# A change to a kernel

A Trainium2 kernel in Tile. Each change is traced through the code before it is run; then its result is given, and at the end why.

## The inputs

From the reference program:

~~~python
D_MODEL = 1024
BATCH = 1
SEQ = 256
DEPTH = 2
HEAD_DIM = 64
GDN_WIDTH = 3 * D_MODEL // 8
CONV_WIDTH = D_MODEL // 4
FOX_WIDTH = D_MODEL - GDN_WIDTH - CONV_WIDTH
MIX_WIDTH = GDN_WIDTH + CONV_WIDTH + FOX_WIDTH
GDN_HEADS = GDN_WIDTH // HEAD_DIM
FOX_HEADS = FOX_WIDTH // HEAD_DIM
GDN_SHORT_CONV = 4
GDN_CHUNK = 64
CONV_KERNEL = 31
FOX_BLOCK = 128
FFN_DENSE = ((8 * D_MODEL // 3 + 127) // 128) * 128
N_EXPERTS = 8
TOP_K = 2
FFN_EXPERT = 7 * D_MODEL // 2
MOE_BLOCK = 128
N_DENSE = (DEPTH + 1) // 2
N_MOE = DEPTH // 2
DEEPNORM_ALPHA = (2 * DEPTH) ** 0.25
DEEPNORM_BETA = (8 * DEPTH) ** -0.25
LN_EPS = 1e-5
NORM_EPS = 1e-6
IN_SIZES = (GDN_WIDTH, GDN_WIDTH, GDN_WIDTH, GDN_HEADS, GDN_HEADS, GDN_WIDTH,
            2 * CONV_WIDTH,
            FOX_WIDTH, FOX_WIDTH, FOX_WIDTH, FOX_HEADS)
IN_COLS = sum(IN_SIZES)
CHUNK = 64
WINDOW = 128
WIN_CHUNKS = WINDOW // CHUNK
BAND = (WIN_CHUNKS + 1) * CHUNK
ATTN_WIDTH = D_MODEL // 2
LRU_WIDTH = D_MODEL
def setup_inputs(seed=0):
    out = dict(first_inputs(seed))
    for name, value in second_inputs(seed + 1).items():
        if name != "x":
            out[name + "_2"] = value
    return out
def setup_inputs(seed=0):
    import zlib
    import numpy as np
    out = dict(_drawn_inputs(seed))
    spreads = {}
    factors = {'gdn_norm_w': 3.478,
     'cnv_dw_b': 3.565,
     'cnv_ln_g': 3.551,
     'cnv_ln_b': 7.442,
     'gate_bias_2': 3.543,
     'attn_sinks_2': 23.894,
     'lru_ba_2': 8.0,
     'lru_bx_2': 4.388,
     'mem_norm_2': 8.0,
     'conv_b_2': 2.873,
     'ffn2_norm_2': 4.315}
    for name, (base, spread) in spreads.items():
        noise = np.random.default_rng([zlib.crc32(name.encode()), seed]).standard_normal(out[name].shape)
        drawn = base * np.exp(spread * noise) if base else spread * noise
        out[name] = jnp.asarray(drawn.astype(out[name].dtype))
    for name, factor in factors.items():
        out[name] = (out[name] * factor).astype(out[name].dtype)
    return out
~~~

## The kernel

This version passes the check below. Parts that the changes do not touch are left out, as marked.

~~~python
import math
from contextlib import ExitStack
import numpy as np
import concourse.bass as bass
import concourse.tile as tile
from concourse import mybir
F32 = mybir.dt.float32
F32R = mybir.dt.float32r
BF16 = mybir.dt.bfloat16
I32 = mybir.dt.int32
AF = mybir.ActivationFunctionType
ALU = mybir.AluOpType
AX = mybir.AxisListType
PSUM = bass.MemoryType.PSUM
T = 256
D = 1024
KD = 8
FF = 2816
KF = 22
FE = 3584
NE = 8
ALPHA = 4.0 ** 0.25
CH = 2048
NEG = -1.0e30
LEVELS = (16, 32)
# ... lines 26 to 28 left out
    same = (j // 64) == (c // 64)
# ... lines 30 to 73 left out
C_OFF, C_ARR = _consts()
C_N = C_OFF["mL"][0]
C_F = (C_ARR.shape[1] - C_N) // 128
MASKS = ("mL", "mA", "mC") + tuple(f"M{b}" for b in LEVELS) + tuple(f"M_same{b}" for b in LEVELS + (64,))
def _cols(v):
    return np.ascontiguousarray(np.asarray(v).reshape(-1, 128).T)
def _params(inp):
    cols, rows = {}, {}
# ... lines 82 to 102 left out
def _pack(d, axis):
    offs, arrs, o = {}, [], 0
    for k, v in d.items():
        n = v.shape[-1]
        offs[k] = (o, n)
        arrs.append(v)
        o += n
    return offs, np.ascontiguousarray(np.concatenate(arrs, axis))
_SHAPES = {
# ... lines 112 to 123 left out
P_N, R_N = _pa.shape[1], _ra.shape[0]
SMALL = {
# ... lines 126 to 128 left out
STREAM = {
# ... lines 130 to 133 left out
RAW = 4
NG2 = 12
CS = 1024
FIRST = 768
NHL = 4
LATE = 1
MORE = 2
AHEAD = 3
FILL = (10, 21, 0, 0, 0)
NU = {'br': 32, 'm': 16, 'w': 18}
PSB = {'mm': 3, 'sm': 2, 'fx': 2, 'st': 1}
QPERM = [0, 4, 1, 5, 2, 6, 3, 7]
class K:
    def __init__(self, tc, nc, a, ctx):
        self.tc, self.nc, self.a, self.ctx = tc, nc, a, ctx
        self.log = {s: [] for s in STREAM}
        self.pos = {s: 0 for s in STREAM}
        self.cur = None
        ep = lambda **kw: ctx.enter_context(tc.tile_pool(**kw))
        self.base = ep(name="base", bufs=1)
        self.wp = ep(name="wp", bufs=1)
        self.pm = ep(name="pm", bufs=1, space=PSUM)
        self.ph = None
        self.more, self.nraw = 0, 0
        self.lazy, self.nlazy, self.pin = None, 0, False
    def act(self, out, in_, func, bias=0.0, scale=1.0, **kw):
        if func == AF.Copy:
            return self.nc.scalar.activation(out, in_, func, scale=scale, **kw)
        return self.nc.scalar.activation(out, in_, func, bias=bias, scale=scale, **kw)
    def tt(self, out, a, b, op):
        return self.nc.vector.tensor_tensor(out=out, in0=a, in1=b, op=op)
    def ts(self, out, a, s1, op0, s2=None, op1=None):
        if op1 is None:
            return self.nc.vector.tensor_scalar(out=out, in0=a, scalar1=s1, scalar2=None, op0=op0)
        return self.nc.vector.tensor_scalar(out=out, in0=a, scalar1=s1, scalar2=s2, op0=op0, op1=op1)
    def stt(self, out, a, s, b, op0, op1):
        return self.nc.vector.scalar_tensor_tensor(out=out, in0=a, scalar=s, in1=b, op0=op0, op1=op1)
    def mm(self, out, l, r, start, stop, **kw):
        return self.nc.tensor.matmul(out, lhsT=l, rhs=r, start=start, stop=stop, skip_group_check=True, **kw)
    def mm3(self, out, lp, rp, start, stop):
        (lh, ll), (rh, rl) = lp, rp
        self.mm(out, lh, rh, start, False)
        self.mm(out, lh, rl, False, False)
        self.mm(out, ll, rh, False, stop)
    def tr(self, out, in_):
        n = in_.shape[0]
        return self.nc.tensor.transpose(out, in_, self.c("ident")[:n, :n])
    def split(self, h, l, src, scale=None):
        if scale is None:
            self.act(h, src, AF.Copy)
            self.tt(l, src, h.bitcast(F32), ALU.subtract)
        else:
            self.act(h, src, AF.Copy, scale=scale)
            self.stt(l, src, scale, h.bitcast(F32), ALU.mult, ALU.subtract)
    def c(self, n):
        o, w = C_OFF[n]
        return self.cst[:, o:o + w]
    def p(self, n, i=None):
        o, w = P_OFF[n]
        return self.pc[:, o:o + w] if i is None else self.pc[:, o + i:o + i + 1]
    def r(self, n):
        o, w = R_OFF[n]
        return self.pr[:, o:o + w]
    def setup(self):
        nc, a = self.nc, self.a
        self.pc = self.base.tile([128, P_N], F32, name="pc")
        self.pr = self.base.tile([128, R_N], F32, name="pr")
        self.cst = self.base.tile([128, C_N], F32, name="cst")
        self.wrt = self.base.tile([128, KD, NE], F32, name="wrt")
        self.ready, self.done, self.once = 0, False, False
    def setup2(self):
# ... lines 205 to 217 left out
        t = self.base.tile([128, len(MASKS), 128], BF16, name="mkb")
        nc.gpsimd.tensor_copy(out=t, in_=f[:, :len(MASKS)])
        self.masks = {n: t[:, i] for i, n in enumerate(MASKS)}
        sel = self.base.tile([128, 512], F32R, name="selt")
# ... lines 222 to 224 left out
    def setup3(self):
# ... lines 226 to 232 left out
        self.identb = self.base.tile([128, 128], BF16, name="identb")
        keep(nc.vector.tensor_copy(out=self.identb, in_=self.c("ident")))
        w = lambda n, m: self.base.tile([128, m], F32, name=n)
# ... lines 236 to 255 left out
    def run_pieces(self, st, pieces, pre=None):
        i = 0
        while i < len(pieces):
# ... lines 259 to 264 left out
            while i < j:
# ... lines 266 to 269 left out
                hi = self.wp.tile([128, CS], F32R, name="hi", tag="hi", bufs=NHL)
                lo = self.wp.tile([128, CS], F32R, name="lo", tag="lo", bufs=NHL)
# ... lines 272 to 282 left out
    def raw(self):
        if self.more:
            self.nraw += 1
            if self.nraw % (RAW + self.more) == 0 or self.nraw % (RAW + self.more) > RAW:
                return self.ph.tile([128, CH], F32, name="raw2", tag="raw2", bufs=self.more)
        return self.wp.tile([128, CH], F32, name="raw", tag="raw", bufs=RAW)
    def load_chunk(self, st, pieces, n):
        off = self.pos[st]
        self.pos[st] += 128 * n
        self.log[st].append((tuple(pieces), off, n))
        raw = self.raw()
        src = self.a[st][off:off + 128 * n].rearrange("(p n) -> p n", p=128)
        self.nc.sync.dma_start(out=raw[:, :n], in_=src)
        return raw
    def bank(self, tag="mm", shape=(2, 256), dt=F32):
        return self.pm.tile([128] + list(shape), dt, name="ps_" + tag, tag=tag, bufs=PSB[tag])
    def sb(self, shape, name, dt=F32, bufs=1):
        return self.ph.tile([128] + list(shape), dt, name=name, tag=name, bufs=bufs)
    def projS(self, st, groups, K_, rhs, evict, korder=None, hook=None, pre=None):
        order = korder or list(range(K_))
        pieces = [(n, ix, k * 128, c0, 128) for g in groups for k in order for (n, ix, c0) in g]
        it = self.run_pieces(st, pieces, pre)
        i0 = 0
        self.pin = self.lazy is not None
        for g in groups:
            banks = [self.bank('mm' if j < PSB['mm'] else 'fx') for j in range((len(g) + 1) // 2)]
            for n, k in enumerate(order):
                rp = rhs(k)
                for j in range(len(g)):
                    _, lp = next(it)
                    self.mm3(banks[j // 2][:, j % 2], lp, rp, start=(n == 0 and (j % 2 == 0)), stop=(n == K_ - 1))
            self.pin, self.lazy = False, None
            if hook:
                hook()
            for j in range(0, len(g), 2):
                n = min(2, len(g) - j)
                evict(i0 + j, n, banks[j // 2][:, :n])
            i0 += len(g)
    def projM(self, st, name, idx, col0, w, K_, lhs, evict):
        pieces = [(name, idx, k * 128, col0, w) for k in range(K_)]
        it = self.run_pieces(st, pieces)
        banks = [self.bank(shape=(512,)) for _ in range(2)]
        for k in range(K_):
            lh, ll = lhs(k)
            _, rp = next(it)
            for t in range(2):
                s = slice(t * 128, t * 128 + 128)
                self.mm3(banks[t][:, :w], (lh[:, s], ll[:, s]), rp, start=(k == 0), stop=(k == K_ - 1))
        for t in range(2):
            evict(t, banks[t][:, :w])
    def stats(self, n, mean):
        st = self.bank("st", shape=(2, 2))
        keep = {}
        def mms(c, src, start, stop):
            for t in range(2):
                self.mm(st[:, t, c:c + 1], src[:, t * 128:t * 128 + 128], self.c("one"), start=start and t == 0, stop=stop)
        def add(c, z):
            late, last = c >= max(1, n - LATE), c == n - 1
            if mean:
# ... lines 342 to 347 left out
                else:
                    acc = keep.get('za')
                    if acc is None:
                        acc = keep['za'] = self.base.tile([128, T], F32, name="sz", tag="sz", bufs=1)
                    self.tt(acc, keep['z'], z, ALU.add)
                    keep['z'] = acc
            if c == 0:
                keep['q'] = self.base.tile([128, T], F32, name="sq", tag="sq", bufs=1)
# ... lines 356 to 366 left out
    def rstd(self, var, name):
        o = self.small([2], name + "_r")
        self.nc.gpsimd.tensor_tensor(out=o, in0=var, in1=self.c("mhalf"), op=ALU.pow)
        return o
    def small(self, shape, name, dt=F32, bufs=2):
        return self.base.tile([128] + list(shape), dt, name=name, tag=name, bufs=bufs)
# ... lines 373 to 388 left out
    def rms_finish(self, st, n=D):
        v = self.small([2], "rms_v")
        self.ts(v, st[:, :2, 1], 1.0 / n, ALU.mult, 1e-6, ALU.add)
        r = self.rstd(v, "rms")
        b = self.bank("sm", shape=(T,))
        for t in range(2):
            self.mm(b[:, t * 128:t * 128 + 128], r[:, t:t + 1].to_broadcast([128, 128]), self.c("ident"),
                    start=(t == 0), stop=True)
        R = self.small([T], "R", bufs=2)
        self.act(R, b, AF.Copy)
        return R, r
    def new_x(self, name):
        return self.base.tile([128, KD, T], F32, name=name, tag="xz", bufs=2)
    def new_hl(self):
        h = self.base.tile([128, KD, T], F32R, name="xh", tag="xh", bufs=1)
        l = self.base.tile([128, KD, T], F32R, name="xl", tag="xl", bufs=1)
        return h, l
    def tmp(self, name="tmp", shape=(T,), dt=F32):
        return self.base.tile([128] + list(shape), dt, name=name, tag="tmp", bufs=8)
    def xhl(self, k):
        while self.lazy and self.nlazy < min(KD, k + AHEAD):
            self.lazy(self.nlazy)
            self.nlazy += 1
        return self.xh[:, k], self.xl[:, k]
    def phase(self):
        return self.tc.tile_pool(name="phase", bufs=1)
    def ffn(self, st, n1, n3, n2, idx, evict, rms=None):
        box = {}
        h = self.ph.tile([128, KF, T], F32R, name="ffh", tag="ffh", bufs=1)
        l = self.ph.tile([128, KF, T], F32R, name="ffl", tag="ffl", bufs=1)
        def ev(i, n, ps):
            f = i // 2
            R = box.get('R')
            if R is not None:
                ab = self.sb([2, T], "ffab", bufs=3)
                self.tt(ab, ps, R[:, None, :].to_broadcast([128, 2, T]), ALU.mult)
            else:
                ab = ps
            s = self.tmp("ffs")
            self.act(s, ab[:, 0], AF.Silu)
            self.tt(s, s, ab[:, 1], ALU.mult)
            self.split(h[:, f], l[:, f], s)
        def rhs(k):
            pair = self.xhl(k)
            if rms and k == KD - 1 and not box:
                box['R'] = rms()
            return pair
# ... lines 436 to 441 left out
    def resid_ln(self):
        z = self.new_x("z")
        st, add = self.stats(KD, True)
        x = self.x
        def ev(c0, n, ps):
            for i in range(n):
                c = c0 + i
                self.stt(z[:, c], x[:, c], ALPHA, ps[:, i], ALU.mult, ALU.add)
                add(c, z[:, c])
        return z, st, ev
# ... lines 452 to 454 left out
        st, add = self.stats(KD, False) if gain else (None, None)
        def chunk(c):
            t1 = self.tmp()
            self.tt(t1, z[:, c], b[:, 0], ALU.mult)
            self.tt(t1, t1, b[:, 1], ALU.add)
            self.act(x[:, c], t1, AF.Identity, bias=self.p(bname, c), scale=self.p(gname, c))
            if hl:
                self.split(h[:, c], l[:, c], x[:, c], self.p(gain, c) if gain else None)
            if gain:
                add(c, x[:, c])
# ... lines 465 to 467 left out
    def ffn_block1(self, l):
        with self.phase() as self.ph:
            z, st, ev = self.resid_ln()
            self.ffn('s1', 'ffn_w1', 'ffn_w3', 'ffn_w2', l, ev)
            b = self.ln_finish(st, D, 1e-5)
            self.ln_apply(z, b, f"ln_ffn_g{l}", f"ln_ffn_b{l}")
    def resid_rms(self, scale, gain):
        z = self.new_x("z")
        st, add = self.stats(KD, False)
        x = self.x
        h, l = self.new_hl() if gain else (None, None)
        def ev(c0, n, ps):
            for i in range(n):
                c = c0 + i
                self.stt(z[:, c], ps[:, i], scale, x[:, c], ALU.mult, ALU.add)
                add(c, z[:, c])
                if gain:
                    self.split(h[:, c], l[:, c], z[:, c], self.p(gain, c))
        return z, st, h, l, ev
    def softmax_T(self, segs, sink=None, scale=1.0):
        ns = len(segs)
        m = self.small([2], "fmx", bufs=4)
        sm = self.small([2], "fsum", bufs=4)
        pp = self.ph.tile([128, 2, T], F32, name="fp", tag="fp", bufs=2)
        for j, (s, n) in enumerate(segs):
            self.nc.vector.tensor_reduce(out=m[:, j:j + 1], in_=s, axis=AX.X, op=ALU.max, negate=sink is None)
        if sink is not None:
            self.ts(m[:, :ns], m[:, :ns], sink, ALU.max, -1.0, ALU.mult)
        elif scale != 1.0:
            self.ts(m[:, :ns], m[:, :ns], scale, ALU.mult)
        for j, (s, n) in enumerate(segs):
            self.act(pp[:, j, :n], s, AF.Exp, bias=m[:, j:j + 1], scale=scale, accum_out=sm[:, j:j + 1])
        if sink is not None:
            es = self.small([2], "fes", bufs=4)
            self.act(es[:, :ns], m[:, :ns], AF.Exp, bias=sink)
            self.tt(sm[:, :ns], sm[:, :ns], es[:, :ns], ALU.add)
        self.nc.vector.reciprocal(sm[:, :ns], sm[:, :ns])
        pt = self.bank("fx", shape=(4, 128))
        i = 0
        for j, (s, n) in enumerate(segs):
            self.ts(pp[:, j, :n], pp[:, j, :n], sm[:, j:j + 1], ALU.mult)
            for kt in range(n // 128):
                self.tr(pt[:, i], pp[:, j, kt * 128:kt * 128 + 128])
                i += 1
        sT = self.ph.tile([128, 4, 128], F32, name="fpT", tag="fpT", bufs=3)
        self.act(sT[:, :i], pt[:, :i], AF.Copy)
        out, i = [], 0
        for s, n in segs:
            out.append(sT[:, i:i + n // 128])
            i += n // 128
        return out
    def mixer1(self, l, first=False):
        with self.phase() as self.ph:
            self._mixer1(l, first)
    def _mixer1(self, l, first):
        nc = self.nc
        x = self.x
        W = 'w_in'
        n0 = dict(q=0, k=384, v=768, gate=1164, ga=1548, gb=1804, fq=2060, fk=2444, fv=2828)
        cols = lambda n, m: [(W, l, n0[n] + i * 128) for i in range(m)]
# ... lines 528 to 532 left out
        G = self.sb([5, T], "G")
        def ev_qkv(i0, n, ps):
            for j in range(n):
                i = i0 + j
                if i < 2:
                    self.act(gl[:, i], ps[:, j], AF.Tanh, scale=0.5)
                    continue
                i -= 2
                acc = self.tmp("cacc")
                self.act(acc, ps[:, j], AF.Copy, scale=self.p(f"gcw{l}", i * 4 + 3))
                for s in (1, 2, 3):
                    self.stt(acc[:, s:], ps[:, j, :T - s], self.p(f"gcw{l}", i * 4 + 3 - s), acc[:, s:], ALU.mult, ALU.add)
                self.act(qkv[i // 3][:, i % 3], acc, AF.Silu)
        cl = cols('gb', 2) + cols('q', 9)
# ... lines 547 to 554 left out
        def ev_v(t, ps):
            self.act(fv[:, t], ps[:, :384], AF.Copy)
            self.tt(a1[:, t], ps[:, 384:402], self.r(f"sbias{l}"), ALU.add)
# ... lines 558 to 583 left out
        g, lnb, logf = val[:, :, 0:6], val[:, :, 6:12], val[:, :, 12:18]
        def ev_rest(i0, n, ps):
            for j in range(n):
                i = i0 + j
                if i < 2:
                    self.stt(uu[:, i], gl[:, i], 1.0, ps[:, j], ALU.add, ALU.mult)
                elif i < 5:
                    self.act(fq[:, i - 2], ps[:, j], AF.Copy, scale=0.125)
                elif i < 8:
                    self.act(fk[:, i - 5], ps[:, j], AF.Copy)
                else:
                    self.act(G[:, i - 8], ps[:, j], AF.Copy)
# ... lines 596 to 598 left out
        cl = cols('fq', 3) + cols('fk', 3) + cols('gate', 3)
# ... lines 600 to 618 left out
    def g1(self, name):
        return self.ph.tile([128, 3, 128], F32, name=name, tag="g1", bufs=6)
    def g2(self, name, shape=(3, T)):
        return self.ph.tile([128] + list(shape), F32, name=name, tag="g2", bufs=NG2)
    def rows_r(self, src, ps_rows):
        n = src.shape[2]
        rx = self.ph.tile([128, 2, 128], F32, name="rx", tag="rx", bufs=1)
        self.nc.gpsimd.memset(rx, 0.0)
        hi = rx[:, :, 0:n]
        hr = self.small([2, 12], "rxh", F32R, bufs=1)
        self.act(hr[:, :, :n], src, AF.Copy)
        self.nc.vector.tensor_copy(out=hi, in_=hr[:, :, :n].bitcast(F32))
        self.tt(rx[:, :, 32:32 + n], src, hi, ALU.subtract)
        for t in range(2):
            self.tr(ps_rows[:, t], rx[:, t])
    def gdn_squares(self, qkv):
        ss = self.bank("sm", shape=(2, 12))
        for i in range(6):
            sq = self.tmp("zq")
            self.act(sq, qkv[i // 3][:, i % 3], AF.Square)
            for t in range(2):
                self.mm(ss[:, t, 2 * i:2 * i + 2], sq[:, t * 128:t * 128 + 128], self.c("hsel"),
                        start=(i == 0 and t == 0), stop=True)
        return ss
    def gdn(self, l, qkv, lr, g, lnb, fill):
        nc = self.nc
        q, k, v = qkv
        H = lambda i, par: 2 * i + par
# ... lines 647 to 662 left out
        rows = self.ph.tile([128, T], F32R, name="rows", tag="rows", bufs=1)
        self.act(rows, rp.rearrange("p t c -> p (t c)"), AF.Copy)
        def decay(kind, mask, bias):
            out = [self.g2(f"dec{t}", (2, 3, 128)) for t in range(2)]
            for i in range(3):
# ... lines 668 to 678 left out
        def gram(dec, other):
            for t in range(2):
                s = slice(t * 128, t * 128 + 128)
                for par in range(2):
                    hp = slice(par * 64, par * 64 + 64)
                    pg = self.bank("sm", shape=(3, 128))
                    for i in range(3):
                        self.mm(pg[:, i], k[hp, i, s], other[hp, i, s], start=True, stop=True)
                    self.tt(dec[t][:, par], pg, dec[t][:, par], ALU.mult)
            return dec
        L = gram(decay(0, "mL", rL), k)
# ... lines 690 to 712 left out
        dl = self.ph.tile([128, 12, 16], F32, name="dl", tag="dl", bufs=1)
# ... lines 714 to 718 left out
        xt = self.ph.tile([128, 12, 16], F32, name="xt16", tag="xt16", bufs=1)
        nc.vector.tensor_copy(out=xt, in_=d16)
        prod = self.ph.tile([128, 12 * 16], F32, name="xpr", tag="xpr", bufs=1)
        for i0 in range(0, 16, 2):
            dd = self.ph.tile([128, 2, 192], F32, name="dd", tag="dd", bufs=2)
# ... lines 724 to 735 left out
        X = [self.g2("X", (6, 128)) for _ in range(2)]
        XT = [self.g2("XT", (6, 128)) for _ in range(2)]
        def expand(t, n, b):
            r = 128 // b
            self.tt(XT[t].rearrange("p m (r j) -> p m r j", r=r), n[:, :, None, :].to_broadcast([128, 6, r, b]),
                    self.masks[f"M_same{b}"].rearrange("p (r j) -> p r j", r=r)[:, None].to_broadcast([128, 6, r, b]),
                    ALU.mult)
        for b in LEVELS:
            for t in range(2):
                A = At[t]
# ... lines 746 to 754 left out
                for m in range(6):
                    self.mm(pz[:, m], A[:, m], xc[t][:, m], start=(m == 0), stop=True)
                z = self.tmp("zc", (6, b))
                self.act(z, pz, AF.Copy)
                pd = self.bank("sm", shape=(6, b))
# ... lines 760 to 762 left out
                n = self.ph.tile([128, 6, 2 * b], F32, name="xc", tag=f"xc{b}", bufs=2)
                self.act(n[:, :, 0:b], xc[t], AF.Copy, scale=self.c(f"up{b}"))
                self.stt(n[:, :, b:2 * b], xc[t], self.c(f"low{b}"), pd, ALU.mult, ALU.subtract)
                xc[t] = n
                expand(t, n, 2 * b)
# ... lines 768 to 770 left out
        for i in range(3):
            pe = self.bank("sm", shape=(T,))
            self.mm(pe, self.selq[:, i], rows, start=True, stop=True)
            ee = self.tmp("ee")
            self.act(ee, pe, AF.Exp)
            self.tt(qg[:, i], q[:, i], ee, ALU.mult)
# ... lines 777 to 802 left out
        S = [None]
        for c in range(1, 4):
            s = self.g1("S")
            nc.gpsimd.memset(s, 0.0)
            S.append(s)
        for c in range(4):
            t, half = divmod(c, 2)
# ... lines 810 to 817 left out
            if c < 3:
# ... lines 819 to 821 left out
                for a in range(2):
# ... lines 823 to 825 left out
                    else:
                        for i in range(3):
                            self.stt(S[c + 1][d, i, d], S[c][d, i, d], eg[d, i, c:c + 1], p2[d, i, d], ALU.mult, ALU.add)
            if half == 1:
                po = self.bank("sm", shape=(3, 128))
# ... lines 831 to 840 left out
    def gdn_out(self, l, oS, G, mh, ml):
        og = self.g2("og")
        for i in range(3):
            self.stt(og[:, i], oS[:, i], self.gnm[l][:, i:i + 1], G[:, i], ALU.mult, ALU.mult)
        for t in range(2):
            s = slice(t * 128, t * 128 + 128)
# ... lines 847 to 862 left out
    def conv_taps(self, l, uu):
        acc = self.cv = self.ph.tile([128, 2, T], F32, name="cvacc", tag="cv", bufs=1)
        w = lambda i, j: self.cdw[l][:, i * 31 + j:i * 31 + j + 1]
        for i in range(2):
            self.ts(acc[:, i], uu[:, i], w(i, 30), ALU.mult, self.p(f"cnv_dw_b{l}", i), ALU.add)
        yield
        for s in range(1, 31):
            for i in range(2):
                self.stt(acc[:, i, s:], uu[:, i, :T - s], w(i, 30 - s), acc[:, i, s:], ALU.mult, ALU.add)
            yield
    def conv_norm(self, l, G):
        acc = self.cv
        st, add = self.stats(2, True)
        for i in range(2):
            add(i, acc[:, i])
        b = self.ln_finish(st, 256, 1e-5)
        for i in range(2):
            t1 = self.tmp()
            self.tt(t1, acc[:, i], b[:, 0], ALU.mult)
            self.tt(t1, t1, b[:, 1], ALU.add)
            self.act(G[:, 3 + i], t1, AF.Identity, bias=self.p(f"cnv_ln_b{l}", i), scale=self.p(f"cnv_ln_g{l}", i))
    def fox(self, l, fq, fk, fv, logf, mh, ml):
        pc = self.bank("fx", shape=(2, 6))
        self.mm(pc[:, 0], self.c("triU"), logf[:, 0], start=True, stop=True)
        self.mm(pc[:, 1], self.c("one").to_broadcast([128, 128]), logf[:, 0], start=False, stop=False)
        self.mm(pc[:, 1], self.c("triU"), logf[:, 1], start=False, stop=True)
        cc = self.small([2, 6], "fcc", bufs=1)
        self.act(cc, pc, AF.Copy)
        pr = self.bank("fx", shape=(2, 128))
        self.rows_r(cc, pr)
        cr = self.ph.tile([128, T], F32R, name="cr", tag="cr", bufs=1)
        self.act(cr, pr.rearrange("p t c -> p (t c)"), AF.Copy)
        for i in range(3):
            PT = []
            for par in range(2):
# ... lines 898 to 901 left out
                for t, a, n in ((0, 0, 128), (1, 256, 256)):
# ... lines 903 to 908 left out
                    self.mm(ps[:, a:a + n], fq[hp, i, qt], fk[hp, i, :n], start=False, stop=True)
                    segs.append((ps[:, a:a + n], n))
                PT.append(self.softmax_T(segs))
            po = self.bank("fx", shape=(T,))
            for par in range(2):
                h = 2 * i + par
# ... lines 915 to 919 left out
    def moe(self, l):
        with self.phase() as self.ph:
            self.more, self.nraw = MORE, 0
            st = self._moe(l)
            self.more = 0
            return st
    def router_weights(self, l):
        sm = lambda sh, n: self.small(sh, n, bufs=1)
# ... lines 928 to 939 left out
        self.trib = self.base.tile([128, 2, 128], BF16, name="trib")
        self.nc.gpsimd.tensor_copy(out=self.trib[:, 0], in_=self.c("triS"))
        self.nc.gpsimd.memset(self.trib[:, 1], 1.0)
        ps = self.bank("sm", shape=(2, NE))
# ... lines 944 to 946 left out
    def resid_moe(self):
        z = self.new_x("z")
        x = self.x
        st = self.bank("st", shape=(2, 12))
        zt = [self.g2("zt", (4, 128)) for _ in range(2)]
        pt, keep = [None, None], {}
        def add(c):
# ... lines 954 to 961 left out
            if c == 0:
                keep['q'] = self.base.tile([128, T], F32, name="sq", tag="sq", bufs=1)
                self.act(keep['q'], z[:, c], AF.Square)
                return
            zq = self.tmp("zq")
            self.act(zq, z[:, c], AF.Square)
            if c < KD - LATE:
# ... lines 969 to 973 left out
        def ev(c0, n, ps):
            for c in range(c0, c0 + n):
                self.stt(z[:, c], x[:, c], ALPHA, ps[:, c - c0], ALU.mult, ALU.add)
                add(c)
        return z, (st, zt, pt), ev
    def route(self, z, st, zt, pt):
# ... lines 980 to 983 left out
        self.tt(v, m, m, ALU.mult)
        self.stt(v, st[:, :, 0], 1.0 / D, v, ALU.mult, ALU.subtract)
        self.ts(v, v, 0.0, ALU.max, 1e-5, ALU.add)
        r = self.rstd(v, "ln")
        mr = self.small([2], "ln_mr")
        self.stt(mr, m, -1.0, r, ALU.mult, ALU.mult)
        lg, wt = self.small([2, NE], "lg"), self.small([2, NE], "lgw")
        for t in range(2):
            self.stt(wt[:, t], self.rws[:, 0], mr[:, t:t + 1], self.rws[:, 1], ALU.mult, ALU.add)
            self.stt(lg[:, t], st[:, t, 2:2 + NE], r[:, t:t + 1], wt[:, t], ALU.mult, ALU.add)
        pair = lambda w, ax: (w[:, :, :, None] if ax else w[:, :, None, :]).to_broadcast([128, 2, NE, NE])
        gt, eq = self.small([2, NE, NE], "rgt", bufs=1), self.small([2, NE, NE], "req", bufs=1)
# ... lines 996 to 1003 left out
        self.ts(sel, place, 1.5, ALU.is_lt)
        rp = self.bank("fx", shape=(3, NE))
        for j, i, t in ((0, 0, 0), (1, 1, 0), (1, 0, 1), (2, 1, 0), (2, 1, 1)):
            self.mm(rp[:, j], self.trib[:, i], sel[:, t], start=(j == 0), stop=True)
# ... lines 1008 to 1013 left out
        for t in range(2):
            x0, hi = self.g2("x32", (4, 128)), part(xth, t, 0)
            self.act(hi, zt[t], AF.Identity, bias=mr[:, t:t + 1], scale=r[:, t:t + 1])
            self.act(x0, zt[t], AF.Identity, bias=mr[:, t:t + 1], scale=r[:, t:t + 1])
            self.tt(part(xtl, t, 0), x0, hi.bitcast(F32), ALU.subtract)
        for t in range(2):
            hi = part(xth, t, 1)
            self.act(hi, pt[t], AF.Identity, bias=mr[:, t:t + 1], scale=r[:, t:t + 1])
            self.tt(part(xtl, t, 1), x1[t], hi.bitcast(F32), ALU.subtract)
        rank = self.small([2, NE], "rank")
        self.stt(rank, rp[:, 0:2], 1.0, sel, ALU.add, ALU.mult)
        self.ts(rank, rank, -1.0, ALU.add)
        def rest():
# ... lines 1027 to 1042 left out
        def rest2():
            b = self.bank("st")
            for i, col in enumerate((r, mr)):
                for t in range(2):
                    self.mm(b[:, i, t * 128:t * 128 + 128], col[:, t:t + 1].to_broadcast([128, 128]), self.c("ident"),
                            start=(i == 0 and t == 0), stop=True)
            acc = self.new_x("acc")
            for c in range(KD):
                self.tt(acc[:, c], z[:, c], b[:, 0], ALU.mult)
                self.tt(acc[:, c], acc[:, c], b[:, 1], ALU.add)
            return acc
        def rest3(acc):
            for c in range(KD):
                self.act(acc[:, c], acc[:, c], AF.Identity, bias=self.ag[:, 1, c:c + 1], scale=self.ag[:, 0, c:c + 1])
        tok = lambda w: w.rearrange("p t c b a -> p t (c b) a")
        return tok(xth), tok(xtl), rank, rest, rest2, rest3
# ... lines 1059 to 1062 left out
        def gates():
            box['gate'], box['cnti'] = rest()
            return box['gate']
        def sums(n):
            if n == 0:
                box['acc'] = rest2()
            else:
                rest3(box['acc'])
            return box['acc']
# ... lines 1072 to 1082 left out
        st, add = self.stats(KD, True)
# ... lines 1084 to 1087 left out
    def _experts(self, l, xth, xtl, rank, gates, sums, tile_):
        nc = self.nc
        NB = FE // 512
# ... lines 1091 to 1095 left out
        def prep(e0):
            oh = self.ph.tile([128, 2, 2, 128], F32R, name="oh", tag="oh", bufs=2)
# ... lines 1098 to 1100 left out
            h = self.ph.tile([128, KD, 2, 128], F32R, name="xgh", tag="xgh", bufs=2)
            lo = self.ph.tile([128, KD, 2, 128], F32R, name="xgl", tag="xgl", bufs=2)
            for c in range(KD):
# ... lines 1104 to 1109 left out
                x32 = self.ph.tile([128, 2, 128], F32, name="xg32", tag="xg32", bufs=2)
                g, b = self.p(f"ln_mix_g{l}", c), self.p(f"ln_mix_b{l}", c)
                if e0 or c % 2:
                    self.act(x32, ps, AF.Identity, bias=b, scale=g)
                    self.act(h[:, c], x32, AF.Copy)
                else:
                    self.ts(x32, ps, g, ALU.mult, b, ALU.add)
                    self.act(h[:, c], ps, AF.Identity, bias=b, scale=g)
                self.tt(lo[:, c], x32, h[:, c].bitcast(F32), ALU.subtract)
            if e0 == 0:
                st['gate'] = gates()
            gate = st['gate']
            oht = self.ph.tile([128, 2, 2, 128], F32R, name="oht", tag="oht", bufs=2)
# ... lines 1123 to 1136 left out
        def up(e, fb):
# ... lines 1138 to 1145 left out
            s = self.ph.tile([128, 4, 128], F32, name="es", tag="es", bufs=2)
# ... lines 1147 to 1150 left out
        def down(e, fb, s):
# ... lines 1152 to 1154 left out
            hh = self.ph.tile([128, 4, 128], F32R, name="hh", tag="hh", bufs=2)
            hl = self.ph.tile([128, 4, 128], F32R, name="hl", tag="hl", bufs=2)
            self.split(hh, hl, pt)
            if fb == 0:
                st['y'] = [self.pm.tile([128, 512], F32, name=f"py{i}", tag="fx", bufs=PSB["fx"]) for i in range(2)]
# ... lines 1160 to 1166 left out
            if fb == NB - 1:
                oht, gs = xg[e][2:]
                yh = self.ph.tile([128, KD, 128], F32R, name="yh", tag="yh", bufs=1)
                yl = self.ph.tile([128, KD, 128], F32R, name="yl", tag="yl", bufs=1)
# ... lines 1171 to 1194 left out
    def u(self, tag, name, dt=F32, shape=(T,)):
        return self.ph.tile([128] + list(shape), dt, name=name, tag=tag, bufs=NU[tag])
    def ffn_block2(self, n, l, st, gain):
        with self.phase() as self.ph:
            z, st2, h, lo, ev = None, None, None, None, None
            box = {}
            def evict(c0, n_, ps):
                if not box:
                    box['r'] = self.resid_rms(0.5, gain)
                box['r'][4](c0, n_, ps)
            self.ffn('s2', f"{n}_w_gate_2", f"{n}_w_up_2", f"{n}_w_down_2", l, evict, lambda: self.rms_finish(st)[0])
            z, st2, h, lo, _ = box['r']
            self.x, self.xh, self.xl = z, h, lo
            return st2
    def mem_kv(self, l):
        mt = self.raw().rearrange("p (k t) -> p k t", k=KD)
        self.nc.sync.dma_start(out=mt, in_=self.a['mem'])
        st, add = self.stats(KD, False)
        for c in range(KD):
            add(c, mt[:, c])
        R, r = self.rms_finish(st)
# ... lines 1216 to 1219 left out
        W = 'w_mem_kv_2'
        km = [self.u("w", "km") for _ in range(4)]
        vm = [[self.u("w", "vm") for _ in range(2)] for _ in range(2)]
        def ev_k(i0, n, ps):
            for j in range(n):
                self.tt(km[i0 + j], ps[:, j], R, ALU.mult)
        def ev_v(t, ps):
            for i in range(2):
                self.act(vm[t][i], ps[:, i * T:i * T + T], AF.Copy, scale=r[:, t:t + 1])
        pr = lambda k: (mh[k], ml[k])
        self.projS('s2', [[(W, l, i * 128) for i in range(4)]], KD, pr, ev_k)
        self.projM('s2', W, l, 512, 512, KD, pr, ev_v)
        return km, vm
    def mixer2(self, l, st):
        with self.phase() as self.ph:
            return self._mixer2(l, st)
    def _mixer2(self, l, st):
        nc = self.nc
        W = 'w_in_2'
        R, r = self.rms_finish(st)
        Rb = lambda n: R[:, None, :].to_broadcast([128, n, T])
        o = dict(q=0, k=512, v=640, xr=768, yr=1792, cq=2816, g=3328)
        cols = lambda n, m: [(W, l, o[n] + i * 128) for i in range(m)]
        xr = self.new_x("xr")
        def lru_in(i0, n, ps):
            for j in range(n):
                i = i0 + j
                raw = self.tmp("xraw")
                self.tt(raw, ps[:, j], R, ALU.mult)
                self.act(xr[:, i], raw, AF.Identity, scale=self.p(f"cw2{l}", i * 4 + 3), bias=self.p(f"conv_b_2{l}", i))
                for s in (1, 2, 3):
                    self.stt(xr[:, i, s:], raw[:, :T - s], self.p(f"cw2{l}", i * 4 + 3 - s), xr[:, i, s:],
                             ALU.mult, ALU.add)
        cl = cols('xr', KD)
        self.projS('s2', [cl[:6], cl[6:]], KD, self.xhl, lru_in)
        lw = self.lru_load(l)
        A2 = self.raw().rearrange("p (k t) -> p k t", k=KD)
        aa = [self.u("w", "aa") for _ in range(KD)]
        gi = []
        for i in range(KD):
            ps = self.bank("sm")
            for j in range(2):
                self.mm(ps[:, j], lw[i][:, j], xr[:, i], start=(j == 0), stop=True)
            rr = self.tmp("rr")
            gi.append(self.u("m", "gi"))
            self.act(rr, ps[:, 0], AF.Tanh, scale=0.5, bias=self.hb["lru_ba"][l][:, i:i + 1])
            self.act(gi[i], ps[:, 1], AF.Tanh, scale=0.5, bias=self.hb["lru_bx"][l][:, i:i + 1])
            s8 = self.lsp[l][:, i:i + 1]
            self.act(aa[i], rr, AF.Exp, scale=s8, bias=s8)
            a2 = self.tmp("a2")
            self.act(a2, aa[i], AF.Square)
            self.ts(A2[:, i], a2, 1.0, ALU.min)
            self.stt(gi[i], gi[i], 1.0, xr[:, i], ALU.add, ALU.mult)
        self.act(A2, A2, AF.Sqrt, scale=-0.25, bias=self.c("quart"))
        nc.gpsimd.memset(A2[:, :, 0:1], 0.5)
        for i in range(KD):
            self.tt(gi[i], gi[i], A2[:, i], ALU.mult)
            nc.vector.tensor_tensor_scan(out=aa[i], data0=aa[i], data1=gi[i], initial=0.0, op0=ALU.mult, op1=ALU.add)
        hr = aa
        yr = self.new_x("yr")
        cl = cols('yr', KD)
        def ev_y(i0, n, ps):
            self.tt(yr[:, i0:i0 + n], ps, Rb(n), ALU.mult)
        self.projS('s2', [cl[i:i + 2] for i in range(0, KD, 2)], KD, self.xhl, ev_y)
        self.act(yr, yr, AF.Gelu_apprx_tanh)
        lh = [self.u("br", "lh", F32R) for _ in range(KD)]
        ll = [self.u("br", "ll", F32R) for _ in range(KD)]
        for i in range(KD):
            self.tt(hr[i], hr[i], yr[:, i], ALU.mult)
            self.split(lh[i], ll[i], hr[i])
        qs = [self.u("w", "qs") for _ in range(4)]
        kT = self.u("w", "k2")
        vt = self.u("w", "v2", shape=(2, 128))
        def ev_q(i0, n, ps):
            for j in range(n):
                i = i0 + j
                if i < 4:
                    self.stt(qs[i], ps[:, j], 0.125, R, ALU.mult, ALU.mult)
                else:
                    self.tt(kT, ps[:, j], R, ALU.mult)
        cl = cols('q', 5)
        self.projS('s2', [cl[0:2], cl[2:4], cl[4:5]], KD, self.xhl, ev_q)
        self.projM('s2', W, l, o['v'], 128, KD, self.xhl, lambda t, ps: self.act(vt[:, t], ps, AF.Copy, scale=r[:, t:t + 1]))
        oh = [self.u("br", "oh", F32R) for _ in range(4)]
        ol = [self.u("br", "ol", F32R) for _ in range(4)]
        dist = self.c("dist")
        for i in range(4):
            PT = []
            for kv in range(2):
                hp = slice(kv * 64, kv * 64 + 64)
                h = i + 4 * kv
                slope = 2.0 ** (-8.0 * (h + 1) / 8)
                ps = self.bank("fx", shape=(384,))
                ss = self.ph.tile([128, 384], F32, name="ss", tag="ss", bufs=2)
                for t, a, n in ((0, 0, 128), (1, 128, 256)):
                    self.mm(ps[:, a:a + n], qs[i][hp, t * 128:t * 128 + 128], kT[hp, :n], start=True, stop=True)
                self.stt(ss, dist, -slope, ps, ALU.mult, ALU.add)
                PT.append(self.softmax_T([(ss[:, :128], 128), (ss[:, 128:], 256)], sink=self.r(f"sinks{l}")[:, h:h + 1]))
            po = self.bank("fx", shape=(T,))
            for kv in range(2):
                for t in range(2):
                    for kt in range(t + 1):
                        self.mm(po[kv * 64:kv * 64 + 64, t * 128:t * 128 + 128], vt[:, kt, kv * 64:kv * 64 + 64],
                                PT[kv][t][:, kt], start=(kt == 0), stop=(kt == t))
            self.split(oh[i], ol[i], po)
        cl = cols('cq', 4)
        cq = [self.u("w", "cq") for _ in range(4)]
        def ev_c(i0, n, ps):
            for j in range(n):
                self.tt(cq[i0 + j], ps[:, j], R, ALU.mult)
        self.projS('s2', [cl[0:2], cl[2:4]], KD, self.xhl, ev_c)
        km, vm = self.mem_kv(l)
        mh = [self.u("br", "mah", F32R) for _ in range(4)]
        ml = [self.u("br", "mal", F32R) for _ in range(4)]
        for i in range(4):
            ps = self.bank("fx", shape=(2, T))
            for t in range(2):
                self.mm(ps[:, t], cq[i][:, t * 128:t * 128 + 128], km[i], start=True, stop=True)
            PT = self.softmax_T([(ps[:, t], T) for t in range(2)], scale=128.0 ** -0.5)
            po = self.bank("fx", shape=(T,))
            for t in range(2):
                for kt in range(2):
                    self.mm(po[:, t * 128:t * 128 + 128], vm[kt][i // 2][:, i % 2 * 128:i % 2 * 128 + 128], PT[t][:, kt],
                            start=(kt == 0), stop=(kt == 1))
            self.split(mh[i], ml[i], po)
        gates = {}
        def ev_g(c):
            def ev(i, n, ps):
                gg = self.u("w", "gg")
                self.tt(gg, ps[:, 0], R, ALU.mult)
                self.act(gg, gg, AF.Tanh, scale=0.5, bias=self.hb["gate_bias"][l][:, i * KD + c:i * KD + c + 1])
                gates[c, i] = gg
            return ev
# ... lines 1353 to 1355 left out
        def merge(c):
            br = (('w_attn_out_2', 4, oh, ol), ('w_mem_out_2', 4, mh, ml), ('w_lru_out_2', 8, lh, ll))
            first = None
            for b, (n, K_, h_, l_) in zip((0, 2, 1), br):
                g = gates[c, b]
                def ev(i, n_, ps):
                    self.stt(g, g, 1.0, ps[:, 0], ALU.add, ALU.mult)
                self.projS('s2', [[(n, l, c * 128)]], K_, lambda k: (h_[k], l_[k]), ev)
                if first is None:
                    first = g
# ... lines 1366 to 1368 left out
        NG = 5
        for c in range(NG):
            self.projS('s2', gcol(c), KD, self.xhl, ev_g(c))
        for c in range(KD):
            merge(c)
            if c + NG < KD:
                self.projS('s2', gcol(c + NG), KD, self.xhl, ev_g(c + NG))
        z, st2, h, lo, ev = self.resid_rms(1.0, f"ffn2_norm_2{l}")
        groups = [[('w_out_2', l, c * 128) for c in range(0, 4)]] + [[('w_out_2', l, c * 128)] for c in range(4, 8)]
        self.projS('s2', groups, KD, lambda k: (gh[k], gl[k]), ev)
        self.x, self.xh, self.xl = z, h, lo
        return st2
    def load_x(self, ap):
        x = self.x = self.new_x("x")
        self.nc.sync.dma_start(out=x[:, :2], in_=ap[:, :2])
    def load_rest(self):
        self.nc.sync.dma_start(out=self.x[:, 2:], in_=self.a['x'][:, 2:])
    def split_x(self, gain=None):
        self.xh, self.xl = self.new_hl()
        for c in range(KD):
            self.split(self.xh[:, c], self.xl[:, c], self.x[:, c], self.p(gain, c) if gain else None)
    def x_stats(self):
        st, add = self.stats(KD, False)
        for c in range(KD):
            add(c, self.x[:, c])
        return st
    def final(self, st, out):
        R, _ = self.rms_finish(st)
        y = self.new_x("y")
        for c in range(KD):
            self.stt(y[:, c], self.x[:, c], self.p("final_norm", c), R, ALU.mult, ALU.mult)
            self.nc.sync.dma_start(out=out[:, c], in_=y[:, c])
    def lru_load(self, l):
        nc = self.nc
        w = [self.u("m", "lruw", shape=(2, 128)) for _ in range(KD)]
        for t in w:
            nc.gpsimd.memset(t, 0.0)
        for j in range(2):
            for i0 in (0, 4):
                c = self.u("m", "lruc", shape=(4, 64))
                nc.sync.dma_start(out=c, in_=self.a['lru'][l, j, :, i0:i0 + 4])
                for i in range(4):
                    for a in range(2):
                        s = slice(a * 64, a * 64 + 64)
                        nc.gpsimd.tensor_copy(out=w[i0 + i][s, j, s], in_=c[s, i])
        return w
    def run(self, out):
        self.load_x(self.a['x'])
        self.setup()
        self.mixer1(0, True)
        self.ffn_block1(0)
        self.mixer1(1)
        st = self.moe(1)
        for l in range(2):
            st = self.ffn_block2('ffn1', l, st, f"mix_norm_2{l}")
            st = self.mixer2(l, st)
            st = self.ffn_block2('ffn2', l, st, "ffn1_norm_21" if l == 0 else None)
        self.final(st, out)
# ... lines 1427 to 1442 left out
def _stream(inp, log, size):
    out = np.empty((size,), np.float32)
    cache = {}
    for pieces, off, n in log:
        dst = out[off:off + 128 * n].reshape(128, n)
        o = 0
        for name, idx, row, col, w in pieces:
            if (name, idx) not in cache:
                cache[name, idx] = _weight(inp, name, idx)
            dst[:, o:o + w] = cache[name, idx][row:row + 128, col:col + w]
            o += w
    return out
def _smalls(inp):
    g = lambda n: np.asarray(inp[n])
    tl = lambda m: np.ascontiguousarray(m.T.reshape(KD, 128, T).transpose(1, 0, 2))
    cols, rows = _params(inp)
    lru = np.stack([g('lru_wa_2'), g('lru_wx_2')], 1)
    return {
        'x': tl(g('x')[0]), 'mem': tl(g('mem_2')[0]), 'cst': C_ARR, 'pc': _pack(cols, 1)[1],
        'pr': _pack(rows, 0)[1][None, :],
        'wrt': np.ascontiguousarray(g('moe_router')[0].reshape(KD, 128, NE).transpose(1, 0, 2)),
        'lru': np.ascontiguousarray(lru.reshape(2, 2, 8, 2, 64, 64).transpose(0, 1, 3, 4, 2, 5)).reshape(2, 2, 128, 8, 64),
    }
def _build(nc, tc_cls, main):
    a = {}
    for n, s in SMALL.items():
        a[n] = nc.dram_tensor("in_" + n, list(s), F32, kind="ExternalInput").ap()
    for n, s in STREAM.items():
        a[n] = nc.dram_tensor("in_" + n, [s], F32, kind="ExternalInput").ap()
    out = nc.dram_tensor("out_0", [128, KD, T], F32, kind="ExternalOutput").ap()
    with tc_cls(nc) as tc:
        with ExitStack() as ctx:
            k = K(tc, nc, a, ctx)
            main(k, out)
    return k
def kernel(**inputs):
    import concourse.bacc as _bacc
    import concourse.tile as _tile
    from concourse.bass_utils import run_bass_kernel_spmd as _run
    nc = _bacc.Bacc("TRN2", target_bir_lowering=False, num_devices=1)
    k = _build(nc, _tile.TileContext, lambda k, out: k.run(out))
    arrays = {"in_" + n: v for n, v in _smalls(inputs).items()}
    for n, s in STREAM.items():
        arrays["in_" + n] = _stream(inputs, k.log[n], s)
    r = _run(nc, [arrays], core_ids=[0])
    y = r.results[0]["out_0"]
    return np.ascontiguousarray(y.transpose(2, 1, 0).reshape(T, D))[None]
~~~

## The check

Each version is built for the chip and then run in the instruction-level simulator with its race detector on. The run must end, and the outputs must be finite and agree with the reference within bounds. A version can fail by a data race, a semaphore race, a deadlock, NaN or inf, wrong values, a read of memory that it has not written, or a refusal by the build. The simulator fills memory that was never written with NaN and refuses most reads of bytes that still belong to an earlier tile. Tile gives a tile its slot at its first write; tiles of one tag take their slots in the order in which the code first writes them, while other ready work may be reordered; a deadlock over slots is found when the kernel is built. The race detector takes semaphore waits and drains, with what follows from them, as order. Queue order serves between TensorE's matmuls and transposes, except in the row-tile case below; on another engine it does not order a compute instruction's write after an earlier compute instruction's read, whatever the distance. It also counts as data races, when nothing orders them, two engines on one PSUM bank and 32-partition quadrant, reads included; two matmuls from different row tiles of one tiling mode into one bank and quadrant; and two Pool instructions in which different Q7 cores both read or both write the same 16 partitions, the cores being counted from each operand's start partition. A wait on an engine's compute instruction covers its earlier compute instructions. Most reads of SBUF or PSUM bytes last written under another tensor's name are refused, padding included.

## Change 1, to the kernel above

~~~diff
--- before.py
+++ after.py
@@ -1241,51 +1241,52 @@
         o = dict(q=0, k=512, v=640, xr=768, yr=1792, cq=2816, g=3328)
         cols = lambda n, m: [(W, l, o[n] + i * 128) for i in range(m)]
         xr = self.new_x("xr")
+        gi = [self.u("m", "gi") for _ in range(KD)]
         def lru_in(i0, n, ps):
             for j in range(n):
-                i = i0 + j
-                raw = self.tmp("xraw")
-                self.tt(raw, ps[:, j], R, ALU.mult)
-                self.act(xr[:, i], raw, AF.Identity, scale=self.p(f"cw2{l}", i * 4 + 3), bias=self.p(f"conv_b_2{l}", i))
-                for s in (1, 2, 3):
-                    self.stt(xr[:, i, s:], raw[:, :T - s], self.p(f"cw2{l}", i * 4 + 3 - s), xr[:, i, s:],
-                             ALU.mult, ALU.add)
+                self.tt(gi[i0 + j], ps[:, j], R, ALU.mult)
         cl = cols('xr', KD)
         self.projS('s2', [cl[:6], cl[6:]], KD, self.xhl, lru_in)
         lw = self.lru_load(l)
-        A2 = self.raw().rearrange("p (k t) -> p k t", k=KD)
         aa = [self.u("w", "aa") for _ in range(KD)]
-        gi = []
-        for i in range(KD):
+        A2 = xr
+        def lru(i):
+            raw = gi[i]
+            self.act(xr[:, i], raw, AF.Identity, scale=self.p(f"cw2{l}", i * 4 + 3), bias=self.p(f"conv_b_2{l}", i))
+            for s in (1, 2, 3):
+                self.stt(xr[:, i, s:], raw[:, :T - s], self.p(f"cw2{l}", i * 4 + 3 - s), xr[:, i, s:], ALU.mult, ALU.add)
             ps = self.bank("sm")
             for j in range(2):
                 self.mm(ps[:, j], lw[i][:, j], xr[:, i], start=(j == 0), stop=True)
             rr = self.tmp("rr")
-            gi.append(self.u("m", "gi"))
             self.act(rr, ps[:, 0], AF.Tanh, scale=0.5, bias=self.hb["lru_ba"][l][:, i:i + 1])
             self.act(gi[i], ps[:, 1], AF.Tanh, scale=0.5, bias=self.hb["lru_bx"][l][:, i:i + 1])
             s8 = self.lsp[l][:, i:i + 1]
             self.act(aa[i], rr, AF.Exp, scale=s8, bias=s8)
             a2 = self.tmp("a2")
             self.act(a2, aa[i], AF.Square)
+            self.stt(gi[i], gi[i], 1.0, xr[:, i], ALU.add, ALU.mult)
             self.ts(A2[:, i], a2, 1.0, ALU.min)
-            self.stt(gi[i], gi[i], 1.0, xr[:, i], ALU.add, ALU.mult)
+        yr = [self.u("br", "yr") for _ in range(KD)]
+        cl = cols('yr', KD)
+        def ev_y(i0, n, ps):
+            for j in range(n):
+                self.tt(yr[i0 + j], ps[:, j], R, ALU.mult)
+        step = iter(range(KD))
+        self.projS('s2', [cl[i:i + 2] for i in range(0, KD, 2)], KD, self.xhl, ev_y,
+                   hook=lambda: [lru(next(step)) for _ in range(2)])
         self.act(A2, A2, AF.Sqrt, scale=-0.25, bias=self.c("quart"))
         nc.gpsimd.memset(A2[:, :, 0:1], 0.5)
         for i in range(KD):
             self.tt(gi[i], gi[i], A2[:, i], ALU.mult)
             nc.vector.tensor_tensor_scan(out=aa[i], data0=aa[i], data1=gi[i], initial=0.0, op0=ALU.mult, op1=ALU.add)
         hr = aa
-        yr = self.new_x("yr")
-        cl = cols('yr', KD)
-        def ev_y(i0, n, ps):
-            self.tt(yr[:, i0:i0 + n], ps, Rb(n), ALU.mult)
-        self.projS('s2', [cl[i:i + 2] for i in range(0, KD, 2)], KD, self.xhl, ev_y)
-        self.act(yr, yr, AF.Gelu_apprx_tanh)
+        for t in yr:
+            self.tc.keep_in_program_order(self.act(t, t, AF.Gelu_apprx_tanh))
         lh = [self.u("br", "lh", F32R) for _ in range(KD)]
         ll = [self.u("br", "ll", F32R) for _ in range(KD)]
         for i in range(KD):
-            self.tt(hr[i], hr[i], yr[:, i], ALU.mult)
+            self.tt(hr[i], hr[i], yr[i], ALU.mult)
             self.split(lh[i], ll[i], hr[i])
         qs = [self.u("w", "qs") for _ in range(4)]
         kT = self.u("w", "k2")
@@ -1309,7 +1310,7 @@
                 hp = slice(kv * 64, kv * 64 + 64)
                 h = i + 4 * kv
                 slope = 2.0 ** (-8.0 * (h + 1) / 8)
-                ps = self.bank("fx", shape=(384,))
+                ps = self.bank("sm", shape=(384,))
                 ss = self.ph.tile([128, 384], F32, name="ss", tag="ss", bufs=2)
                 for t, a, n in ((0, 0, 128), (1, 128, 256)):
                     self.mm(ps[:, a:a + n], qs[i][hp, t * 128:t * 128 + 128], kT[hp, :n], start=True, stop=True)
@@ -1332,7 +1333,7 @@
         mh = [self.u("br", "mah", F32R) for _ in range(4)]
         ml = [self.u("br", "mal", F32R) for _ in range(4)]
         for i in range(4):
-            ps = self.bank("fx", shape=(2, T))
+            ps = self.bank("sm", shape=(2, T))
             for t in range(2):
                 self.mm(ps[:, t], cq[i][:, t * 128:t * 128 + 128], km[i], start=True, stop=True)
             PT = self.softmax_T([(ps[:, t], T) for t in range(2)], scale=128.0 ** -0.5)
@@ -1405,7 +1406,7 @@
             nc.gpsimd.memset(t, 0.0)
         for j in range(2):
             for i0 in (0, 4):
-                c = self.u("m", "lruc", shape=(4, 64))
+                c = self.u("br", "lruc", shape=(4, 64))
                 nc.sync.dma_start(out=c, in_=self.a['lru'][l, j, :, i0:i0 + 4])
                 for i in range(4):
                     for a in range(2):
~~~

### Trace

1. The diff, hunk by hunk.
 - `gi` becomes eight "m" tiles created before the `xr` projection. `lru_in` now only writes `gi[i0 + j]` (PSUM times `R`), no longer `tmp` "xraw".
 - `A2 = self.raw()...` goes; `A2 = xr`, in tag "xz". The loop body becomes `lru(i)` with the convolution moved in, and the `gi` multiply moves ahead of the `A2[:, i]` write.
 - `yr` becomes eight "br" tiles instead of a `new_x`; `lru` is called two at a time through `hook`.
 - The gelu runs per tile, under `self.tc.keep_in_program_order`.
 - Score banks of both attentions move from "fx" to "sm" (2 bufs each).
 - `lruc` moves from "m" to "br".

2. Tag "m", 16 slots of 256 fp32. First writes in code order: `gi[0..7]` in `lru_in`, then `lruw` x8 by memset in `lru_load`. That is exactly 16, all live together. Does anything in "m" need a seventeenth slot while they live? `lruc` has moved to "br", and no other printed "m" allocation falls between there and the scan. `lruw` ends with the eighth `lru`, `gi` with its scan. The tiles of `mem_kv` and `merge` whose allocation is left out come later in code order, when both groups are dead. No wait on a later instruction arises.

3. Tag "br", 32 slots. First writes: `lruc` 4, `yr` 8 (12), `lh`/`ll` 16 (28), `oh`/`ol` 8 (36), `mah`/`mal` 8 (44). The first four of `oh`/`ol` take slots 29 to 32; the next need slots freed. `lruc` is dead after its `tensor_copy` reads, `yr[i]` after `self.tt(hr[i], hr[i], yr[i], ALU.mult)`. Twelve freed slots for twelve further tiles: 16 + 8 + 8 = 32 live at the end. It fits exactly, and each release hangs on an earlier instruction. The shapes (4, 64) and (256,) have the same bytes, so the slot size does not grow.

4. Tag "w", 18 slots: `aa` 8, `qs` 4, `k2`, `v2`, `cq` 4 = 18, then `km`. `aa` is now first written inside the hooks, still before `qs`. The order and lifetimes up to `split(lh[i], ll[i], hr[i])` are the same; no new pressure.

5. Tag "xz", 2 bufs: `self.x` is live to `resid_rms` at the end and `xr` is the other. The old third user `yr` is gone. `z` in `resid_rms` takes the slot of `xr`, whose last read is `self.tt(gi[i], gi[i], A2[:, i], ALU.mult)`. Closed.

6. Does the hook run eight times `lru`, and on written data? `[cl[i:i + 2] for i in range(0, KD, 2)]` gives four groups; `if hook: hook()` runs once per group, after its matmuls and before its evict. Trips: lru 0, 1; 2, 3; 4, 5; 6, 7. The iterator ends at 8, with no StopIteration. `gi`: groups of 6 and 2 give evict starts 0, 2, 4, then 6, each n = 2, so all of `gi[0..7]` are written before. `lw` comes from `lru_load`, called before the hooks; memset plus both halves and both j cover each tile.

7. Aliasing inside `lru(i)`. `raw = gi[i]` is read by the Identity and by three stt at shifts 1, 2, 3; then `self.act(gi[i], ps[:, 1], AF.Tanh...)` overwrites it. Could the write come before the shifted reads? `ps` comes from the matmul of `xr[:, i]`, which follows the last stt, so the data chain itself orders Tanh after all reads of `raw`. Closed by that chain.

8. `xr[:, i]` is overwritten by `self.ts(A2[:, i], a2, 1.0, ALU.min)`. Its readers are the matmuls (ended before `ps` is read, and `a2` descends from `rr`, but `rr` descends only from `ps[:, 0]`, j = 0) and the stt on `gi`. The j = 1 matmul is upstream of the stt through `gi[i]`. The stt and ts are neighbours on VectorE, where queue order does not order a write after an earlier read. Both go through the same tile `xr` and the same slice, so the WAR is in the access history that Tile turns into a semaphore wait; nothing is in a critical section. The value order is right too: the stt reads `xr` before the overwrite in code, whereas the old order would have read a2. Closed.

9. `self.act(A2, A2, AF.Sqrt...)` reads the whole of `xr`; every slice has been replaced after trip 4's hook. The tile is [128, 8, 256], as the old view was. The Pool memset of column 0 follows, then the multiplies; both see the same tile. GpSimd touches SBUF only.

10. PSUM in `lru`: "sm" [2, 256] fp32 is one 2 KiB bank; start on j = 0 clears it, and j = 1 writes its own columns with clear bits, so it overwrites. ACT reads both halves and frees it. The projection banks are "mm", one per group, so the interleaved `lru` matmuls never clear an open group's bits. PE order in the code: group, `lru` matmuls, next group; these wait on ACT and VectorE work coded before them and not on later evicts. No cycle.

11. Attention banks on "sm". (384,) is 1536 bytes, (2, 256) is 2048; each fits one bank. Local attention with `hp` at 0 and 64 uses row tiles 0 and 64. Could two row tiles meet in one bank? Within one `ps` only one `hp` is used. i = 0 kv = 0 takes one bank, kv = 1 the other; i = 1 reuses a bank only after the stt that reads `ps` is done, and that stt waited for both matmuls. So a semaphore chain runs from PE to VectorE to PE, not queue order alone. The last trip is the same. In memory attention `ps` is read by two `tensor_reduce` and two Exp before release, while `pt` and `po` rotate in "fx", now two users on two bufs. The `sm` use in `rms_finish` of `mem_kv` ends before those scores.

12. `yr`: `ev_y` writes `yr[i0 + j]` from `ps[:, j]`, with i0 = 0, 2, 4, 6. Each gelu is in place on ACT, then multiplied with `hr[i]`. The table function is unchanged. Is the pinning method legal? Its definition is not printed; `setup3` wraps an instruction in a `keep(...)` whose binding is left out. Pinning to program order agrees with an order that steps 2 to 10 show feasible, so it cannot close a cycle.

13. Removed: `raw()` for `A2` frees one of the four stream slots, and `mem_kv` still takes its own. "tmp" loses "xraw". No wait depended on them other than their own slot releases. No pool grows. `Rb` is left defined and unused.

14. Weighing. The riskiest access is the write of `A2[:, i]` over `xr[:, i]`, closed by the moved `self.stt(gi[i], gi[i], 1.0, xr[:, i], ...)` and the tracked WAR. Next are the exact fits of 16 "m" and 32 "br" slots, which close with no spare. The remaining doubt lies in the left-out allocations of `mem_kv` and `merge` and the builder method. The forecast is a pass.

Verdict before the run: it passes the check (chance of passing: 85 in 100).

### Result

The version passed the check.

## Why change 1 passed

A near version deadlocked:

~~~text
DeadlockException: Deadlock detected!
Tile lruc_26657 (needed by I-26658, InstDMACopy from kernel.py::1408) is waiting for a slot of tag 'm' of pool 'phase' (bufs=16); all of that tag's slots are held by gi_26389, gi_26390, gi_26391, gi_26392, gi_26393, gi_26394, gi_26395, gi_26396, lruw_26641, lruw_26642, lruw_26643, lruw_26644, lruw_26645, lruw_26646, lruw_26647, lruw_26648.
Tile yr_26706 (needed by I-26796, InstTensorTensor from kernel.py::164) is waiting for a slot of tag 'xz' of pool 'base' (bufs=2); all of that tag's slots are held by xr_26388, z_25839.
If the tiles on a line above must be live at the same time, raise bufs= for their tag or give some of them another tag.
[cut]
~~~

From that version to this one:

~~~diff
--- before.py
+++ after.py
@@ -1249,6 +1249,6 @@
         self.projS('s2', [cl[:6], cl[6:]], KD, self.xhl, lru_in)
         lw = self.lru_load(l)
-        A2 = self.raw().rearrange("p (k t) -> p k t", k=KD)
         aa = [self.u("w", "aa") for _ in range(KD)]
+        A2 = xr
         def lru(i):
             raw = gi[i]
@@ -1266,10 +1266,11 @@
             a2 = self.tmp("a2")
             self.act(a2, aa[i], AF.Square)
+            self.stt(gi[i], gi[i], 1.0, xr[:, i], ALU.add, ALU.mult)
             self.ts(A2[:, i], a2, 1.0, ALU.min)
-            self.stt(gi[i], gi[i], 1.0, xr[:, i], ALU.add, ALU.mult)
-        yr = self.new_x("yr")
+        yr = [self.u("br", "yr") for _ in range(KD)]
         cl = cols('yr', KD)
         def ev_y(i0, n, ps):
-            self.tt(yr[:, i0:i0 + n], ps, Rb(n), ALU.mult)
+            for j in range(n):
+                self.tt(yr[i0 + j], ps[:, j], R, ALU.mult)
         step = iter(range(KD))
         self.projS('s2', [cl[i:i + 2] for i in range(0, KD, 2)], KD, self.xhl, ev_y,
@@ -1281,9 +1282,10 @@
             nc.vector.tensor_tensor_scan(out=aa[i], data0=aa[i], data1=gi[i], initial=0.0, op0=ALU.mult, op1=ALU.add)
         hr = aa
-        self.act(yr, yr, AF.Gelu_apprx_tanh)
+        for t in yr:
+            self.tc.keep_in_program_order(self.act(t, t, AF.Gelu_apprx_tanh))
         lh = [self.u("br", "lh", F32R) for _ in range(KD)]
         ll = [self.u("br", "ll", F32R) for _ in range(KD)]
         for i in range(KD):
-            self.tt(hr[i], hr[i], yr[:, i], ALU.mult)
+            self.tt(hr[i], hr[i], yr[i], ALU.mult)
             self.split(lh[i], ll[i], hr[i])
         qs = [self.u("w", "qs") for _ in range(4)]
@@ -1405,5 +1407,5 @@
         for j in range(2):
             for i0 in (0, 4):
-                c = self.u("m", "lruc", shape=(4, 64))
+                c = self.u("br", "lruc", shape=(4, 64))
                 nc.sync.dma_start(out=c, in_=self.a['lru'][l, j, :, i0:i0 + 4])
                 for i in range(4):
~~~

The tightest place is tag "m" (`'m': 16`). Eight `gi` stay live from `lru_in` to their scans. `lru_load` then writes eight `lruw`, which makes 16 before `lruc` is written. The line that keeps this right is `c = self.u("br", "lruc", shape=(4, 64))`, in a tag with 32 slots.

The near version still had `self.u("m", "lruc", ...)`, and its message lists exactly those eight `gi` and eight `lruw` as holders. The matmuls reading `lw[i][:, j]` need the copies out of `lruc`. `gi` and `lruw` are released only after work behind those copies, so the cycle closes. Before change 1, `gi` was first written after `lru_load`, so `lruc` could be freed first.

The message's second line has `yr` waiting in "xz" (2 slots) behind `xr` and `z`. `xr` is read in `lru`, which is itself stuck, so this line is likely downstream; whether it would deadlock alone is not run. The list of "br" `yr` tiles removes that need, and lets `A2 = xr` keep its slot past the projection. The `stt` moved before the `A2[:, i]` write keeps the values right.

The deciding rule, that a tile waits while all its tag's slots are held, comes from the message; the counts come from the code.

The trace in hindsight. Step 2 decided it: 8 `gi` plus 8 `lruw` fill 16, and `lruc` is elsewhere. Step 5 closed the second line of the message, since `yr` no longer asks for an "xz" slot. Step 3's recount holds for the printed tiles: 4 + 8 + 16 + 8 + 8 = 44 first writes over 32 slots, with 12 freed earlier.

Step 2 places the hidden allocations of `mem_kv` and `merge` later in code order without counting them, and step 3 leaves them out; step 13's "unused" for `Rb` covers printed lines only; step 12 reasoned about `keep_in_program_order` without its definition. The pass settles that these cause no build deadlock or refusal here. It settles nothing about a chip.

To carry over. When a change makes tiles live earlier, as `gi` here, recount that tag at the next loader that writes into it, including the loader's short-lived staging tiles, and check that none of the holders needs the staged data before it can be released.
